# A change to a kernel

A Trainium2 kernel in Tile for eight cores. Each change is traced through the code before it is run; then its result is given, and at the end why.

## The inputs

From the reference program:

~~~python
D_MODEL = 1024
BATCH = 1
SEQ = 256
DEPTH = 2
N_HEADS = 4
HEAD_DIM = 64
V_DIM = 2 * HEAD_DIM
ATTN_QK = N_HEADS * 2 * HEAD_DIM
ATTN_V = N_HEADS * V_DIM
ROPE_THETA = 10000.0
Q_BLOCK = 128
CONV_CH = 512
CONV_K = 31
CONV_PAD = (CONV_K - 1) // 2
IN_SPLITS = (ATTN_QK, 2 * ATTN_QK, 2 * ATTN_QK + ATTN_V,
             2 * ATTN_QK + ATTN_V + 2 * CONV_CH)
IN_COLS = 2 * ATTN_QK + ATTN_V + 2 * CONV_CH + 2 * D_MODEL
D_FF = 2816
N_EXPERTS = 8
TOP_K = 2
D_EXPERT = 3584
N_DENSE = (DEPTH + 1) // 2
N_MOE = DEPTH // 2
PLE_DIM = 256
EPS = 1e-6
kernel_name = "hybrid_diffattn_conformer_moe_encoder"
_drawn_inputs = setup_float32
def setup_float32(seed: int = 0) -> dict:
    key = jax.random.key(0)
    ks = iter(jax.random.split(key, 40))
    def w(shape, fan_in):
        return jax.random.normal(next(ks), shape, jnp.float32) * (fan_in ** -0.5)
    def gain(shape):
        return 1.0 + 0.02 * jax.random.normal(next(ks), shape, jnp.float32)
    def bias(shape, scale=0.02):
        return scale * jax.random.normal(next(ks), shape, jnp.float32)
    return {
        "x": jax.random.normal(next(ks), (BATCH, SEQ, D_MODEL), jnp.float32),
        "p": jax.random.normal(next(ks), (DEPTH, BATCH, SEQ, PLE_DIM), jnp.float32),
        "g_mix": gain((DEPTH, D_MODEL)),
        "w_in": w((DEPTH, D_MODEL, IN_COLS), D_MODEL),
        "lam": 0.1 * jax.random.normal(next(ks), (DEPTH, 4, HEAD_DIM), jnp.float32),
        "g_subln": gain((DEPTH, V_DIM)),
        "w_attn_out": w((DEPTH, ATTN_V, D_MODEL), ATTN_V),
        "conv_w": w((DEPTH, CONV_K, CONV_CH), CONV_K),
        "conv_b": bias((DEPTH, CONV_CH)),
        "conv_ln_g": gain((DEPTH, CONV_CH)),
        "conv_ln_b": bias((DEPTH, CONV_CH)),
        "w_conv_out": w((DEPTH, CONV_CH, D_MODEL), CONV_CH),
        "w_o": w((DEPTH, D_MODEL, D_MODEL), D_MODEL),
        "g_ffn": gain((DEPTH, D_MODEL)),
        "w_ff_gu": w((N_DENSE, D_MODEL, 2 * D_FF), D_MODEL),
        "w_ff_down": w((N_DENSE, D_FF, D_MODEL), D_FF),
        "w_router": w((N_MOE, D_MODEL, N_EXPERTS), D_MODEL),
        "b_router": bias((N_MOE, N_EXPERTS), 0.01),
        "we_gu": w((N_MOE, N_EXPERTS, D_MODEL, 2 * D_EXPERT), D_MODEL),
        "we_down": w((N_MOE, N_EXPERTS, D_EXPERT, D_MODEL), D_EXPERT),
        "g_ple": gain((DEPTH, D_MODEL)),
        "w_ple_gate": w((DEPTH, D_MODEL, D_MODEL), D_MODEL),
        "w_ple_proj": w((DEPTH, PLE_DIM, D_MODEL), PLE_DIM),
        "g_final": gain((D_MODEL,)),
    }
def setup_float32(seed=0):
    import zlib
    import numpy as np
    out = dict(_drawn_inputs(seed))
    spreads = {}
    factors = {'g_subln': 12.343,
     'conv_ln_g': 5.968,
     'conv_ln_b': 13.487,
     'b_router': 39.6,
     'g_ple': 54.07,
     'g_final': 8.339,
     'g_ffn': 4.422}
    for name, (base, spread) in spreads.items():
        noise = np.random.default_rng([zlib.crc32(name.encode()), seed]).standard_normal(out[name].shape)
        drawn = base * np.exp(spread * noise) if base else spread * noise
        out[name] = __import__('jax').numpy.asarray(drawn.astype(out[name].dtype))
    for name, factor in factors.items():
        out[name] = (out[name] * factor).astype(out[name].dtype)
    return out
def setup_inputs():
    return {k: jnp.asarray(v).astype(jnp.bfloat16) for k, v in setup_float32(0).items()}
~~~

## The kernel

This version passes the check below. Parts that the changes do not touch are left out, as marked.

~~~python
import math
import numpy as np
import concourse.bass as bass
from concourse import mybir
F32, F16, BF, I32 = mybir.dt.float32, mybir.dt.float16, mybir.dt.bfloat16, mybir.dt.int32
AF, ALU, AX = mybir.ActivationFunctionType, mybir.AluOpType, mybir.AxisListType
RG = [list(range(8))]
EPS = 1e-6
KB = 1024
def input_shard_spec():
    A = ("core_a", "core_b", "hbm")
    return {
        "p": (None, None, A, None),
        "w_attn_out": (None, None, A),
        "w_conv_out": (None, None, A),
        "w_o": (None, A, None),
        "w_ff_down": (None, A, None),
        "we_gu": (None, ("core_a", "core_b"), None, None),
        "we_down": (None, ("core_a", "core_b"), "hbm", None),
        "conv_w": (None, None, ("core_a", "core_b")),
        "conv_b": (None, ("core_a", "core_b")),
    }
def _consts():
    ident = np.eye(128, dtype=np.float32)
    perm = np.zeros((128, 128), np.float32)
    for d in range(128):
        if d % 64 < 32:
            perm[d + 32, d] = -1.0
        else:
            perm[d - 32, d] = 1.0
    tri = np.triu(np.ones((128, 128), np.float32), 1)
# ... lines 32 to 37 left out
def kernel(tc, ins, outs):
# ... lines 39 to 49 left out
    with es:
# ... lines 51 to 57 left out
        def ps(shape, dt=F32, tag=None):
            if tag is None:
                tag = f"ps{bank[0] % bank[1]}"
                bank[0] += 1
            return pp.tile(shape, dt, name="ps", tag=tag)
        loads = []
        capk = [3000]
        def load(o, i):
# ... lines 66 to 72 left out
            if loads:
                tc.add_manual_dep(
# ... lines 75 to 81 left out
            for prev, nb in reversed(loads):
                tot += nb
                if tot > cap and prev is not ins_:
                    tc.add_manual_dep(
# ... lines 86 to 92 left out
        def mm(o, l, r, start=True, stop=True):
            return nc.tensor.matmul(o, lhsT=l, rhs=r, start=start, stop=stop)
        V, S, G = nc.vector, nc.scalar, nc.gpsimd
        def spin(n, dep):
            p0 = ps([128, 256])
            for j in range(n):
                mm(p0[0 : dep.shape[1]], dep, c16[:, 128:384] if dep.dtype == F16 else onesb2, j == 0, j == n - 1)
        def table(fn, dep):
            S.activation(warm[0:1, 0:1], dep, fn, scale=0.0)
        def rstd_from(s_, shape, bias, back=True):
            r = tp.tile(shape, F32, name="rt", tag="t")
            S.activation(r[:], s_, AF.Sqrt, bias=bias)
            if back:
                table(AF.Tanh, r[0:1, 0:1])
            y = tp.tile(shape, F32, name="ry", tag="t")
            V.reciprocal(y[:], r[:])
            return y
        x = ins["x"][0]
        x_sb = big.tile([128, 2, 1024], BF, name="x_sb", offset=64 * KB)
        c16 = cp.tile([128, 640], F16, name="c16")
        vrow = cp.tile([56, 128], BF, name="vrow")
        vrow2 = cp.tile([18, 128], BF, name="vrow2")
        warm = cp.tile([1, 8], F32, name="warm")
        V.memset(warm[:], 0.0)
        cwr = cp.tile([62, 128], BF, name="cwr")
        wrf = cp.tile([128, 8, 8], F32, name="wrf")
        lamr = big.tile([128, 512], BF, name="lamr", offset=74 * KB)
        gsr = cp.tile([128, 2, 128], BF, name="gsr")
        br = cp.tile([32, 8], BF, name="br")
        oh = cp.tile([128, 2, 8], F32, name="oh")
        prs = [wk.tile([32, 256], BF, name=f"pr{i}", tag=f"oo{i}") for i in range(2)]
        cs2 = cp.tile([128, 2, 384], F16, name="cs2")
        csv = cs_d.rearrange("p (t n) -> p t n", t=2)
        D = nc.sync.dma_start
# ... lines 127 to 133 left out
        def load_vecs_a():
            G.dma_start(out=vrow2[0:2, :], in_=ins["conv_b"][:, :])
            for nm, r0 in (("conv_ln_g", 2), ("conv_ln_b", 10)):
                G.dma_start(out=vrow2[r0 : r0 + 8, :], in_=ins[nm].rearrange("i (h p) -> (i h) p", p=128))
            G.dma_start(out=gsr[:].rearrange("p i e -> p (i e)"), in_=ins["g_subln"].rearrange("i e -> (i e)").partition_broadcast(128))
        def load_vecs_b():
            D(out=vrow[16:32, :], in_=ins["g_ffn"].rearrange("i (k p) -> (i k) p", p=128))
            D(out=vrow[32:48, :], in_=ins["g_ple"].rearrange("i (k p) -> (i k) p", p=128))
            D(out=vrow[48:56, :], in_=ins["g_final"].rearrange("(k p) -> k p", p=128))
            D(out=xo[:], in_=x[bass.ds(pid * 32, 32), :])
            for i in range(2):
                D(out=prs[i][:], in_=ins["p"][i, 0])
            D(out=br[:], in_=ins["b_router"][0].partition_broadcast(32))
            for e in range(2):
                D(out=oh[:, e, :], in_=oh_d[bass.ds(head * 2 + e, 1), :].rearrange("a e -> (a e)").partition_broadcast(128))
        xo = cp.tile([32, 1024], BF, name="xo", tag="row2k")
        W = [dict(), dict()]
        def pump(q, kb=None, gate=None):
            done = 0
            while kb is None or done < kb:
                nxt = next(q, None)
                if nxt is None:
                    return
                ins_ = load(*nxt)
                if gate is not None:
                    tc.add_manual_dep(
                        ins_.ins,
                        gate.ins.name,
                        mybir.DependencyInfo(mybir.DependencyClass.Sync, mybir.DependencyReason.DATA),
                        reason="gate",
                    )
                    gate = None
                done += loads[-1][1] // KB
        def chain(*gs):
            for g in gs:
                yield from g
        def load_mixer(i):
# ... lines 171 to 179 left out
            ):
                t = big.tile([128, 8, n], BF, name=f"{nm}{i}", offset=o)
                o += 16 * n
                c0 = 0
                for off, c in subs:
                    for k in range(0, 8, 4 if i else 8):
                        k1 = k + (4 if i else 8)
                        yield t[:, k:k1, c0 : c0 + c], win[:, k:k1, bass.ds(off, c)]
                    c0 += c
# ... lines 189 to 193 left out
            t = big.tile([128, 4, 128], BF, name=f"ao{i}", offset=o)
# ... lines 195 to 197 left out
            t = big.tile([128, 4, 128], BF, name=f"co{i}", offset=o)
# ... lines 199 to 201 left out
            t = big.tile([128, 1024], BF, name=f"wo{i}", offset=o)
            yield t[:], ins["w_o"][i]
            w["wo"] = t
        def load_ple(i, o):
            t = big.tile([128, 8, 1024], BF, name=f"plg{i}", offset=o)
            W[i]["plg"] = t
            v = ins["w_ple_gate"][i].rearrange("(k p) c -> p k c", p=128)
            for k in range(8):
                yield t[:, k, :], v[:, k, :]
            t = big.tile([128, 2, 1024], BF, name=f"plp{i}", offset=o + 16 * KB)
            for k in range(2):
                yield t[:, k, :], ins["w_ple_proj"][i, k * 128 : k * 128 + 128, :]
            W[i]["plp"] = t
# ... lines 215 to 217 left out
        fgu = big.tile([128, 8, 2, 352], BF, name="fgu", offset=100 * KB)
# ... lines 219 to 222 left out
        fdn = big.tile([128, 3, 1024], BF, name="fdn", offset=94 * KB)
# ... lines 224 to 227 left out
        E = [dict(gu=[], dn=[]) for _ in range(2)]
        base, dbase = (0, 84 * KB), (56 * KB, 28 * KB)
        def load_gu(e, c):
            t = big.tile([128, 8, 2, 256], BF, name=f"gu{e}_{c}", offset=base[e] + c * 8 * KB)
            E[e]["gu"].append(t)
            v = ins["we_gu"][0, e].rearrange("(k p) c -> p k c", p=128)
            for s in range(2):
                for k in range(0, 8, 4):
                    yield (
                        t[:, k : k + 4, s, :],
                        v[:, k : k + 4, bass.ds(qb * 1792 + s * 3584 + c * 256, 256)],
                    )
        def load_dn(e, c):
            t = big.tile([128, 2, 1024], BF, name=f"dn{e}_{c}", offset=dbase[e] + c * 4 * KB)
            E[e]["dn"].append(t)
            for k in range(2):
                r = c * 256 + k * 128
                yield t[:, k, :], ins["we_down"][0, e, r : r + 128, :]
        hT = [
            big.tile([128, 8, 8, 32], F16, name="hT0", offset=88 * KB),
            cp.tile([128, 8, 8, 32], F16, name="hT1", tag="hT1"),
        ]
        def xprep(fill):
            ssq = []
            for j in range(2):
                t = wk.tile([128, 1], F32, name=f"ssq{j}")
                junk = big.tile([128, 1024], F16, name=f"junk{j}", offset=(70 + 2 * j) * KB)
                if j:
# ... lines 256 to 258 left out
                    )
                else:
                    S.activation(junk[:], x_sb[:, j, :], AF.Square, scale=1.0 / 32, accum_out=t[:])
                ssq.append(t)
# ... lines 263 to 265 left out
            for j in range(2):
                rst = wk.tile([128, 1], F32, name=f"rst{j}")
                V.reciprocal(rst[:], ssq[j][:])
                dg = big.tile([128, 2, 128], F16, name=f"dg{j}", offset=68 * KB + j * 512)
# ... lines 270 to 279 left out
        def xevac(q):
            j, kk, p0 = xpp[q]
            V.tensor_tensor(
                hT[0][:, 4 * j : 4 * j + 4, kk * 4 : kk * 4 + 4, :].rearrange("p r k i -> p k r i"),
                p0[:].rearrange("p k (r i) -> p k r i", r=4),
                gmix(0)[:, kk * 4 : kk * 4 + 4].unsqueeze(2).unsqueeze(3).to_broadcast([128, 4, 4, 32]),
                ALU.mult,
            )
# ... lines 288 to 291 left out
        idb = cp.tile([128, 128], BF, name="idb")
        onesh = cp.tile([128, 2, 128], F16, name="onesh")
        onesb = cp.tile([128, 128], BF, name="onesb")
        onesf = cp.tile([128, 128], F32, name="onesf")
        onesl = cp.tile([128, 128], BF, name="onesl")
        onesb2 = onesb[:].unsqueeze(1).to_broadcast([128, 2, 128])
        epsc = cp.tile([128, 1], F32, name="epsc")
        V.memset(epsc[:], EPS)
        epsc2 = cp.tile([128, 1], F32, name="epsc2")
# ... lines 301 to 311 left out
        vec = cp.tile([128, 58], F32, name="vec")
        gfin = vec[:, 48:56]
        cw = cp.tile([128, 62], F32, name="cw")
        gsb = cp.tile([128, 2, 128], F32, name="gsb")
        lnh = cp.tile([128, 16], F32, name="lnh")
        lamp = big.tile([128, 4, 64], F32, name="lamp", offset=75 * KB)
        lams = cp.tile([128, 4], F32, name="lams")
        nlam = cp.tile([128, 2], F32, name="nlam")
        pT = cp.tile([128, 2, 2, 32], BF, name="pT")
        xT = cp.tile([128, 8, 32], F32, name="xT")
        def make_diag(i):
            diag = sp.tile([128, 32, 128], BF, name=f"diag{i}", offset=0)
            G.tensor_tensor(
                diag[:, 0:31, :],
                idb[:].unsqueeze(1).to_broadcast([128, 31, 128]),
                cw[:, i * 31 : i * 31 + 31].unsqueeze(2).to_broadcast([128, 31, 128]),
                ALU.mult,
            )
            return diag
        ET = mybir.EngineType
# ... lines 332 to 354 left out
        def late_vecs():
            p0 = ps([128, 18], BF)
            nc.tensor.transpose(p0[:], vrow2[:], idb[0:18, 0:18])
            V.tensor_copy(vec[:, 56:58], p0[:, 0:2])
            V.tensor_scalar(lnh[:], p0[:, 2:18], 0.5, None, ALU.mult)
# ... lines 360 to 375 left out
        def norm_begin(g, sq, xg, p0):
            def post(h):
                S.activation(hv(sq, h), hv(xT, h), AF.Square)
                V.tensor_tensor(hv(xg, h), hv(xT, h), gb(g, h), ALU.mult)
                for k in range(4 * h, 4 * h + 4):
                    mm(p0[:], onesb[:], sq[:, k, :], k == 0, k == 7)
            return post
        def norm_tiles():
            return (
                tp.tile([128, 8, 32], BF, name="nsq", tag="t"),
                tp.tile([128, 8, 32], F32, name="nxg", tag="t"),
                ps([128, 32]),
            )
        def norm_end(sq, xg, p0, d, n_spin):
            spin(4, sq[:, 0:4, :].rearrange("p k i -> p (k i)"))
            r = rstd_from(p0[:], [128, 32], epsc[:])
            g_ = V.tensor_tensor(d[:], xg[:], r[:].unsqueeze(1).to_broadcast([128, 8, 32]), ALU.mult)
            spin(n_spin, d[:, 0:4, :].rearrange("p k i -> p (k i)"))
            return g_
        def mixer(i, cc, B, sems, late=lambda: None, late2=lambda: None, feed=lambda *a: None):
# ... lines 396 to 403 left out
            qk = big.tile([128, 384], F16, name=f"qk{i}", offset=146432)
# ... lines 405 to 412 left out
            t1 = big.tile([128, 384], F32, name=f"t1{i}", offset=143360)
            t2 = big.tile([128, 384], F32, name=f"t2{i}", offset=144896)
            qkr = big.tile([128, 384], F16, name=f"qkr{i}", offset=147200)
            zp = wk.tile([128, 208], F16, name="zp", tag="zp")
            V.memset(zp[:], 0.0)
            sg = tp.tile([128, 160], F32, name="sg", tag="t")
# ... lines 419 to 445 left out
            nmx = wk.tile([128, 2], F32, name="nmx", tag="nmx")
            pe = big.tile([128, 2, 256], F32, name=f"pe{i}", offset=148 * KB)
            sm = wk.tile([128, 2], F32, name="sm", tag="sm")
# ... lines 449 to 457 left out
            vt = big.tile([128, 256], F16, name=f"vt{i}", offset=143360)
# ... lines 459 to 462 left out
            v_sb = wk.tile([128, 2, 128], F16, name="v_sb", tag="v_sb")
# ... lines 464 to 468 left out
            rc = wk.tile([128, 1], F32, name="rc", tag="rc")
            V.reciprocal(rc[:], sm[:, 1:2])
            es_ = wk.tile([128, 1], F32, name="es", tag="es")
            V.scalar_tensor_tensor(es_[:], sm[:, 0:1], EPS, sm[:, 0:1], ALU.mult, ALU.mult)
            V.scalar_tensor_tensor(rc[:], rc[:], nlam[:, i : i + 1], sm[:, 0:1], ALU.mult, ALU.mult)
            a = wk.tile([128, 256], F16, name="a", tag="a")
# ... lines 475 to 479 left out
            cn = wk.tile([128, 4, 32], F32, name="cn", tag="cn")
            V.tensor_tensor(cn[:], cvw, bc(pmu[:]), ALU.subtract)
            aT = wk.tile([128, 2, 128], F16, name="aT", tag="aT")
            V.tensor_copy(aT[:], pat[:])
            csq = tp.tile([128, 4, 32], BF, name="csq", tag="t")
# ... lines 485 to 491 left out
            osq = tp.tile([128, 128], BF, name="osq", tag="t")
            oss = wk.tile([128, 1], F32, name="oss", tag="oss")
            S.activation(osq[:], po[:], AF.Square, scale=128.0**-0.5, accum_out=oss[:])
            rt = wk.tile([128, 1], F32, name="so", tag="so")
            S.activation(rt[:], oss[:], AF.Sqrt, bias=es_[:])
            ro = wk.tile([128, 1], F32, name="ro", tag="ro")
# ... lines 498 to 500 left out
            on = wk.tile([128, 128], F16, name="on", tag="on")
# ... lines 502 to 507 left out
            ct = wk.tile([128, 4, 32], F32, name="ct", tag="ct")
# ... lines 509 to 517 left out
            for s in range(2):
# ... lines 519 to 521 left out
                t = tp.tile([128, 256], F32, name="sgt", tag="t")
                ins_ = S.activation(t[:], pgt[:], AF.Tanh, scale=0.5)
                tc.add_manual_dep(
# ... lines 525 to 540 left out
            for q in range(4):
# ... lines 542 to 547 left out
                if q < 2:
                    S.activation(dst, src, AF.Copy, scale=0.5)
                else:
                    g_ = V.tensor_scalar(dst, src, 0.5, None, ALU.mult)
            feed(3, g_)
            spin(9, B["y"][:, 0:128])
            reduce_parts(cc, pt, B["yr"], sems[3:5])
        def halves():
            return [wk.tile([128, 8, 4, 32], F16, name=f"part_{h}", tag=f"part{h}") for h in range(2)]
        def reduce_parts(cc, pt, rr, sems):
            table(AF.Sqrt, pt[0][0:1, 0, 3, 0:1])
            incs = []
            for h in range(2):
                incs.append(
                    cc.remote_dma_broadcast_einops(
                        rr[:, h], pt[h][:], remote_sem=sems[h], rearrange="R p S k i -> S p R k i"
                    )
                )
            for h in range(2):
                cc.wait_inc(sems[h], incs[h], acquire=[rr[:, h]])
        def mixer_bufs(i):
            B = {}
            B["or"] = big.tile([128, 8, 128], F16, name=f"or{i}", offset=130 * KB)
            B["zr"] = big.tile([128, 8, 4, 32], F16, name=f"zr{i}", offset=132 * KB)
            B["yr"] = big.tile([128, 2, 8, 4, 32], F16, name=f"yr{i}", offset=134 * KB)
            B["cvr"] = cp.tile([128, 4, 2, 32], F16, name=f"cvr{i}", tag="Bcvr")
            B["cv"] = cp.tile([128, 2, 4, 32], F16, name=f"cv{i}", tag="Bcv")
            B["z"] = cp.tile([128, 4, 32], F16, name=f"z{i}", tag="Bz")
            B["o"] = cp.tile([128, 128], F16, name=f"o{i}", tag="Bo")
            B["y"] = cp.tile([128, 256], F16, name=f"y{i}", tag="By")
            return B
        def outs_of(B):
            return [B[k][:] for k in ("or", "zr", "yr", "cvr")]
        hv = lambda t, h: t[:, 4 * h : 4 * h + 4, :]
        gb = lambda g, h: g[:, 4 * h : 4 * h + 4].unsqueeze(2).to_broadcast([128, 4, 32])
        def fold(rr, post):
            for h in range(2):
                p0 = ps([128, 4, 32])
                for r in range(8):
                    mm(p0[:], idf, rr[:, h, r], r == 0, r == 7)
                V.tensor_tensor(hv(xT, h), hv(xT, h), p0[:], ALU.add)
                post(h)
        def ple(i, rr, post2):
            w = W[i]
            ppw = ps([128, 8, 32])
            def proj():
                for m in range(8):
                    for k in range(2):
                        mm(ppw[:, m, :], w["plp"][:, k, m * 128 : m * 128 + 128], pT[:, i, k, :], k == 0, k == 1)
            if i == 0:
                proj()
            hp = wk.tile([128, 8, 32], F16, name="hp", tag="hp")
            sq = tp.tile([128, 8, 32], BF, name="nsq", tag="t")
            p0 = ps([128, 32])
            p1 = [ps([128, 4, 32]), ps([128, 4, 32])]
            th = [tp.tile([128, 4, 32], F32, name="pth", tag="t") for h in range(2)]
            tg = [tp.tile([128, 4, 32], F32, name="ptg", tag="t") for h in range(2)]
            def post(h):
                S.activation(hv(sq, h), hv(xT, h), AF.Square)
                V.scalar_tensor_tensor(hv(hp, h), hv(xT, h), 1.0 / 16, gb(gple(i), h), ALU.mult, ALU.mult)
            with tc.manual_schedule(engines={ET.PE, ET.DVE, ET.Activation}):
                fold(rr, post)
                for k in range(4):
                    mm(p0[:], onesb[:], sq[:, k, :], k == 0, False)
                for h in range(2):
                    for m in range(8):
                        for k in range(4 * h, 4 * h + 4):
                            mm(
                                p1[m // 4][:, m % 4, :],
                                w["plg"][:, k, m * 128 : m * 128 + 128],
                                hp[:, k, :],
                                k == 0 and m % 4 == 0,
                                k == 7 and m % 4 == 3,
                            )
                    if h == 0:
                        for k in range(4, 8):
                            mm(p0[:], onesb[:], sq[:, k, :], False, k == 7)
                r = rstd_from(p0[:], [128, 32], epsc[:], False)
                if i:
                    proj()
                spin(12, hp[:, 4:8, :].rearrange("p k i -> p (k i)"))
                for h in range(2):
                    V.tensor_tensor(th[h][:], p1[h][:], r[:].unsqueeze(1).to_broadcast([128, 4, 32]), ALU.mult)
                    S.activation(th[h][:], th[h][:], AF.Tanh, scale=8.0)
                for h in range(2):
                    V.scalar_tensor_tensor(tg[h][:], th[h][:], 1.0, hv(ppw, h), ALU.add, ALU.mult)
                for h in range(2):
                    V.scalar_tensor_tensor(hv(xT, h), tg[h][:], 0.5, hv(xT, h), ALU.mult, ALU.add)
                post2()
        B0 = mixer_bufs(0)
        hf = big.tile([128, 8, 8, 32], F16, name="hf", offset=84 * KB)
        rr0 = big.tile([128, 2, 8, 4, 32], F16, name="rr0", offset=60 * KB)
        hs = cp.tile([128, 8, 32], F16, name="hs", tag="hs")
        hs1 = cp.tile([128, 8, 32], F16, name="hs1", tag="hs")
        with tc.collective(replica_groups=RG, shared_outs=outs_of(B0) + [hf[:], rr0[:], hT[1][:]], sems=9) as cc:
            sm_ = cc.sems
            mixer(
                0,
                cc,
                B0,
                sm_,
                late=late_vecs,
                late2=late_prep,
                feed=lambda n, g: pump(q_ple, (0, 0, 1100, 1300)[n], g),
            )
            nt = norm_tiles()
            fold(B0["yr"], norm_begin(gffn(0), *nt))
            g_ = norm_end(*nt, hs, 13)
            pump(q_ple, None, g_)
            pump(q_gu0, 2900, g_)
            inc = cc.remote_dma_broadcast_einops(hf[:], hs[:], remote_sem=sm_[5], repeat="R p k i -> S p R k i")
            cc.wait_inc(sm_[5], inc, acquire=[hf[:]])
            act = wk.tile([128, 3, 256], F16, name="fact", tag="fact")
            for f, n in ((0, 128), (1, 128), (2, 96)):
                pgu = []
                for s in range(2):
                    p0 = ps([128, 256])
                    for k in range(8):
                        mm(p0[0:n], fgu[:, k, s, f * 128 : f * 128 + n], hf[:, :, k, :], k == 0, k == 7)
                    pgu.append(p0)
                th = tp.tile([128, 256], F32, name="fth", tag="t")
                S.activation(th[0:n], pgu[0][0:n], AF.Tanh, scale=0.5)
                V.scalar_tensor_tensor(th[0:n], th[0:n], 1.0, pgu[0][0:n], ALU.add, ALU.mult)
                V.scalar_tensor_tensor(act[0:n, f, :], th[0:n], 0.5, pgu[1][0:n], ALU.mult, ALU.mult)
            pt = halves()
            for m in range(8):
                p0 = ps([128, 256])
                for f, n in ((0, 128), (1, 128), (2, 96)):
                    mm(p0[:], fdn[0:n, f, m * 128 : m * 128 + 128], act[0:n, f, :], f == 0, f == 2)
                g_ = (V.tensor_copy if m // 4 else S.copy)(
                    pt[m // 4][:, :, m % 4, :], p0[:].rearrange("p (s i) -> p s i", s=8)
                )
            pump(q_m1, 3100, g_)
            reduce_parts(cc, pt, rr0, sm_[6:8])
            nt = norm_tiles()
            def post0():
                sq, xg, pn = nt
                for h in range(2):
                    V.tensor_tensor(hv(sq, h), hv(xT, h), hv(xT, h), ALU.mult)
                V.tensor_tensor(xg[:], xT[:], gmix(1).unsqueeze(2).to_broadcast([128, 8, 32]), ALU.mult)
                for k in range(8):
                    mm(pn[:], onesb[:], sq[:, k, :], k == 0, k == 7)
            ple(0, rr0, post0)
            g_ = norm_end(*nt, hs1, 13)
            pump(q_m1, None, g_)
            pump(q_gu0, 1400, g_)
            inc = cc.remote_dma_broadcast_einops(hT[1][:], hs1[:], remote_sem=sm_[8], repeat="R p k i -> S p R k i")
            cc.wait_inc(sm_[8], inc, acquire=[hT[1][:]])
        diag[1] = make_diag(1)
        B1 = mixer_bufs(1)
        htk = cp.tile([128, 2, 1024], F16, name="htk")
        LG = cp.tile([128, 2, 8], F32, name="LG")
        hsf = cp.tile([128, 8, 32], F32, name="hsf")
        hs2 = cp.tile([128, 8, 32], F16, name="hs2", tag="hs")
        hto = cp.tile([32, 1024], F16, name="hto", tag="row2k")
        lgo = cp.tile([32, 8], F32, name="lgo")
        with tc.collective(replica_groups=RG, shared_outs=outs_of(B1) + [htk[:], LG[:]], sems=7) as cc:
            sm_ = cc.sems
            mixer(1, cc, B1, sm_, feed=lambda n, g: pump(q_gu0, (0, 900, 1200, 1100)[n], g))
            sq = tp.tile([128, 8, 32], BF, name="nsq", tag="t")
            pn, pl = ps([32, 1]), ps([32, 8])
            def post(h):
                S.activation(hv(sq, h), hv(xT, h), AF.Square)
                V.tensor_tensor(hv(hsf, h), hv(xT, h), gb(gffn(1), h), ALU.mult)
                for k in range(4 * h, 4 * h + 4):
                    mm(pn[:], sq[:, k, :], onesb[:, 0:1], k == 0, k == 7)
                for k in range(4 * h, 4 * h + 4):
                    mm(pl[:], hsf[:, k, :], wrf[:, k, :], k == 0, k == 7)
            fold(B1["yr"], post)
            rn = wk.tile([32, 1], F32, name="rn1")
            S.activation(rn[:], pn[:], AF.Sqrt, bias=epsc[0:32, :])
            V.tensor_scalar(hs2[:], hsf[:], 1.0 / 16, None, ALU.mult)
            rf = wk.tile([32, 1], F32, name="rf1")
            V.reciprocal(rf[:], rn[:])
            V.scalar_tensor_tensor(lgo[:], pl[:], rf[:], br[:], ALU.mult, ALU.add)
            rg = wk.tile([32, 1], F32, name="rg1")
            V.tensor_scalar(rg[:], rf[:], 16.0, None, ALU.mult)
            inc = cc.remote_dma_broadcast_einops(
                LG[:], lgo[:], remote_sem=sm_[5], repeat="R (a b) f -> S (R a) b f", sizes={"b": 2}
            )
            cc.wait_inc(sm_[5], inc, acquire=[LG[:]])
            p0, p1 = ps([32, 512], F16), ps([32, 512], F16)
            for k in range(8):
                nc.tensor.transpose((p1 if k // 4 else p0)[:, k % 4 * 128 : k % 4 * 128 + 128], hs2[:, k, :], idf)
            S.activation(hto[:, 0:512], p0[:], AF.Copy, scale=rg[:])
            table(AF.Tanh, hto[0:1, 0:1])
            g_ = V.tensor_scalar(hto[:, 512:1024], p1[:], rg[:], None, ALU.mult)
            capk[0] = 2200
            pump(q_gu0, None, g_)
            pump(chain(*(load_gu(1, c) for c in range(7))), None, g_)
            spin(8, hs2[:, 0:4, :].rearrange("p k i -> p (k i)"))
            inc = cc.remote_dma_broadcast_einops(
                htk[:], hto[:], remote_sem=sm_[6], repeat="R (a b) f -> S (R a) b f", sizes={"b": 2}
            )
            cc.wait_inc(sm_[6], inc, acquire=[htk[:]])
        mx8 = wk.tile([128, 2, 8], F32, name="mx8")
        lo = wk.tile([128, 2, 2], F32, name="lo")
        tmp8 = wk.tile([128, 2, 2, 8], F32, name="tmp8")
        V.tensor_tensor(
            tmp8[:],
            LG[:].unsqueeze(2).to_broadcast([128, 2, 2, 8]),
            oh[:].unsqueeze(1).to_broadcast([128, 2, 2, 8]),
            ALU.mult,
        )
        for b in range(2):
            V.max(out=mx8[:, b, :], in_=LG[:, b, :])
        V.tensor_reduce(lo[:], tmp8[:], AX.X, ALU.add)
        v1, v2 = mx8[:, :, 0], mx8[:, :, 1]
        mk16 = wk.tile([128, 2, 2], F16, name="mk16")
        V.tensor_tensor(mk16[:], lo[:], v2.unsqueeze(2).to_broadcast([128, 2, 2]), ALU.is_ge)
        msk = wk.tile([128, 2, 2], F32, name="msk")
        V.tensor_tensor(msk[:], lo[:], v2.unsqueeze(2).to_broadcast([128, 2, 2]), ALU.is_ge)
        pcn = ps([1, 2])
        for b in range(2):
            mm(pcn[:], onesh[:, 1, 0:1], mk16[:, b, :], b == 0, b == 1)
        pps = ps([128, 2, 2])
        mm(pps[:, 0, :], tri, mk16[:, 0, :])
        mm(pps[:, 1, :], tri, mk16[:, 1, :], True, False)
        mm(pps[:, 1, :], onesh[:, 0, :], mk16[:, 0, :], False, True)
        spin(6, mk16[:, 0, :])
        ccf = wk.tile([1, 2], F32, name="ccf")
        V.tensor_scalar(ccf[:], pcn[:], 1.0 / 16, -17.0 / 32, ALU.max, ALU.add)
        cci = wk.tile([1, 2], I32, name="cci")
        V.tensor_copy(cci[:], ccf[:])
        pos = wk.tile([128, 2, 2], F32, name="pos")
        V.tensor_copy(pos[:], pps[:])
        ENG = (mybir.EngineType.PE, mybir.EngineType.Activation, mybir.EngineType.DVE)
        cls = []
        for e in range(2):
            v = nc.values_load(cci[0:1, e : e + 1], engines=ENG, min_val=0, max_val=15)
            cls.append({g: v for g in ENG})
        sel = [[None] * 2 for _ in range(2)]
        for e in range(2):
            for b in range(2):
                t = wk.tile([128, 256], F16, name=f"sel{e}{b}")
                s_op = V.tensor_scalar(t[:], iota, pos[:, b, e : e + 1], msk[:, b, e : e + 1], ALU.is_equal, ALU.mult)
                sel[e][b] = t
        def after_sel(op):
            tc.add_manual_dep(
                op.ins,
                s_op.ins.name,
                mybir.DependencyInfo(mybir.DependencyClass.NoSync, mybir.DependencyReason.SCHED_ONLY),
                reason="order",
            )
        dd = wk.tile([128, 2], F32, name="dd")
        after_sel(V.tensor_tensor(dd[:], v2, v1, ALU.subtract))
        S.activation(dd[:], dd[:], AF.Exp)
        wt = wk.tile([128, 2, 2], F32, name="wt")
        after_sel(V.tensor_tensor(wt[:], lo[:], v1.unsqueeze(2).to_broadcast([128, 2, 2]), ALU.subtract))
        S.activation(wt[:], wt[:], AF.Exp)
        V.tensor_scalar(dd[:], dd[:], 1.0, None, ALU.add)
        V.reciprocal(dd[:], dd[:])
        V.tensor_tensor(wt[:], wt[:], dd[:].unsqueeze(2).to_broadcast([128, 2, 2]), ALU.mult)
        V.tensor_tensor(wt[:], wt[:], msk[:], ALU.mult)
        bank[1] = 4
        ysb = [big.tile([128, 2, 512], F16, name=f"ysb{h}", offset=(147 + 2 * h) * KB) for h in range(2)]
        for h in range(2):
            after_sel(V.memset(ysb[h][:], 0.0))
        xgs = [
            cp.tile([128, 8, 256], F16, name="xg0", tag="hT1"),
            sp.tile([128, 8, 256], F16, name="xg1", offset=4 * KB),
        ]
        swTs = [wk.tile([128, 2, 2, 128], F16, name=f"swT{e}") for e in range(2)]
        selw = [[wk.tile([128, 256], F16, name=f"selw{e}{b}", tag=("a", "aT", "v_sb", "selw")[2 * e + b]) for b in range(2)] for e in range(2)]
        def scatter_weights(e):
            for b in range(2):
                p0 = ps([128, 2, 128], F16)
                for st in range(2):
                    nc.tensor.transpose(p0[:, st, :], selw[e][b][:, st * 128 : st * 128 + 128], idf)
                S.copy(swTs[e][:, :, b, :], p0[:])
        def gather(e):
            for k in range(0, 8, 2):
                p0 = ps([128, 2, 256])
                for j in range(2):
                    for b in range(2):
                        mm(p0[:, j, :], htk[:, b, (k + j) * 128 : (k + j) * 128 + 128], sel[e][b][:], b == 0, b == 1)
                (S.copy if k % 4 else V.tensor_copy)(xgs[e][:, k : k + 2, :], p0[:])
        def expert(e, N):
            xg = xgs[e]
            NS = (N + 127) // 128
            gu, dn = E[e]["gu"], E[e]["dn"]
            act = big.tile([128, 14, N], F16, name=f"eact{e}_{N}", offset=140 * KB)
            B = min(7, 256 // N)
            for f in range(0, 14, B):
                nb = min(B, 14 - f)
                p0 = ps([128, 2, nb, N])
                for j in range(nb):
                    for s in range(2):
                        for k in range(8):
                            c = (f + j) % 2 * 128
                            mm(p0[:, s, j, :], gu[(f + j) // 2][:, k, s, c : c + 128], xg[:, k, 0:N], k == 0, k == 7)
                th = tp.tile([128, nb, N], F32, name="eth", tag="t")
                S.activation(th[:], p0[:, 0], AF.Tanh, scale=0.5)
                V.scalar_tensor_tensor(th[:], th[:], 1.0, p0[:, 0], ALU.add, ALU.mult)
                V.scalar_tensor_tensor(act[:, f : f + nb, :], th[:], 0.5, p0[:, 1], ALU.mult, ALU.mult)
                if f == 0:
                    scatter_weights(e)
                    if e == 0:
                        gather(1)
            rows = [min(128, N - st * 128) for st in range(NS)]
            if N % 128 in (0, 96, 112):
                po = [[ps([r, 512]) for hh in range(2)] for r in rows]
                for f in range(14):
                    for st in range(NS):
                        for hh in range(2):
                            mm(
                                po[st][hh][:],
                                act[:, f, st * 128 : st * 128 + rows[st]],
                                dn[f // 2][:, f % 2, hh * 512 : hh * 512 + 512],
                                f == 0,
                                f == 13,
                            )
                for st in range(NS):
                    for hh in range(2):
                        (S.copy if hh else V.tensor_copy)(
                            ysb[hh][0 : rows[st], st, :], po[st][hh][:]
                        )
                if e:
                    table(AF.Sqrt, ysb[0][0:1, NS - 1, 0:1])
                    scatter(e, 0, NS, rows)
                    scatter(e, 1, NS, rows)
            else:
                yT = [sp.tile([128, 4, N], F16, name=f"yT{e}_{N}_{h}", offset=h * 2 * KB) for h in range(2)]
                po = [ps([128, 2, N]) for q in range(4)]
                f1 = 10 if N > 128 else 12
                def down(f, m):
                    mm(
                        po[m // 2][:, m % 2, :],
                        dn[f // 2][:, f % 2, m * 128 : m * 128 + 128],
                        act[:, f, :],
                        f == 0 and m % 2 == 0,
                        f == 13 and m % 2 == 1,
                    )
                def turn(hh):
                    for st in range(NS):
                        p0 = ps([rows[st], 512], F16)
                        for m in range(4):
                            nc.tensor.transpose(
                                p0[:, m * 128 : m * 128 + 128], yT[hh][:, m, st * 128 : st * 128 + rows[st]], idf
                            )
                        (S.copy if st else V.tensor_copy)(ysb[hh][0 : rows[st], st, :], p0[:])
                for f in range(f1):
                    for m in range(8):
                        down(f, m)
                for q in range(4):
                    for f in range(f1, 14):
                        for j in range(2):
                            down(f, 2 * q + j)
                    (S.copy if q % 2 else V.tensor_copy)(yT[q // 2][:, q % 2 * 2 : q % 2 * 2 + 2, :], po[q][:])
                    if q == 2:
                        turn(0)
                if e:
                    scatter(e, 0, NS, rows)
                turn(1)
                if e:
                    table(AF.Sqrt, ysb[1][0:1, NS - 1, 0:1])
                    scatter(e, 1, NS, rows)
        def scatter(e, h, NS, rows):
            for m in range(4 * h, 4 * h + 4):
                for st in range(NS):
                    mm(
                        yacc[m // 2][:, m % 2, :],
                        ysb[h][0 : rows[st], st, m % 4 * 128 : m % 4 * 128 + 128],
                        swTs[e][0 : rows[st], st, :, :],
                        e == 0 and st == 0 and m % 2 == 0,
                        e == 1 and st == NS - 1 and m % 2 == 1,
                    )
                for j in (m - 1, m) if e and m % 2 else ():
                    (S.copy if h else V.tensor_copy)(
                        pt[h][:, :, j % 4, :].rearrange("p s (a b) -> p b s a", b=2),
                        yacc[j // 2][:, j % 2, :].rearrange("p (b s a) -> p b s a", b=2, s=8),
                    )
        gather(0)
        for e in range(2):
            for b in range(2):
                V.tensor_scalar(selw[e][b][:], sel[e][b][:], wt[:, b, e : e + 1], None, ALU.mult)
        yacc = [ps([128, 2, 256], tag=f"ps{4 + j}") for j in range(4)]
        for c in tc.Switch(cls[0], 16):
            expert(0, 16 * (c + 1))
        pump(chain(*(load_dn(1, c) for c in range(7)), load_ple(1, 0)))
        for h in range(2):
            scatter(0, h, 2, (128, 128))
        pt = halves()
        for c in tc.Switch(cls[1], 16):
            expert(1, 16 * (c + 1))
        bank[1] = 8
        rr1 = big.tile([128, 2, 8, 4, 32], F16, name="rr1", offset=20 * KB)
        og = big.tile([128, 2, 2, 512], BF, name="og", offset=24 * KB)
        oo = [wk.tile([32, 512], BF, name=f"oo{h}", tag=f"oo{h}") for h in range(2)]
        hfin = cp.tile([128, 8, 32], F16, name="hfin")
        with tc.collective(replica_groups=RG, shared_outs=[rr1[:], og[:]], sems=4) as cc:
            sm_ = cc.sems
            reduce_parts(cc, pt, rr1, sm_[0:2])
            sq = tp.tile([128, 8, 32], BF, name="nsq", tag="t")
            pn = ps([32, 1])
            pf = [ps([32, 512], F16), ps([32, 512], F16)]
            def post2():
                for h in range(2):
                    V.tensor_tensor(hv(sq, h), hv(xT, h), hv(xT, h), ALU.mult)
                for h in range(2):
                    V.scalar_tensor_tensor(hv(hfin, h), hv(xT, h), 1.0 / 16, gb(gfin, h), ALU.mult, ALU.mult)
                for k in range(8):
                    mm(pn[:], sq[:, k, :], onesb[:, 0:1], k == 0, k == 7)
                for k in range(8):
                    nc.tensor.transpose(pf[k // 4][:, k % 4 * 128 : k % 4 * 128 + 128], hfin[:, k, :], idf)
            ple(1, rr1, post2)
            rn = wk.tile([32, 1], F32, name="rn")
            S.activation(rn[:], pn[:], AF.Sqrt, scale=1.0 / 256, bias=epsc2[0:32, :])
            rf = wk.tile([32, 1], F32, name="rf")
            V.reciprocal(rf[:], rn[:])
            V.tensor_scalar(oo[1][:], pf[1][:], rf[:], None, ALU.mult)
            S.activation(oo[0][:], pf[0][:], AF.Copy, scale=rf[:])
            incs = []
            for h in range(2):
                incs.append(
                    cc.remote_dma_broadcast_einops(
                        og[:, h], oo[h][:], remote_sem=sm_[2 + h], repeat="R (a b) f -> S (R a) b f", sizes={"b": 2}
                    )
                )
            for h in range(2):
                cc.wait_inc(sm_[2 + h], incs[h], acquire=[og[:, h]])
        for h in range(2):
            (nc.scalar if h else nc.sync).dma_start(
                out=out[0].rearrange("(p b) (h f) -> p h b f", b=2, h=2)[:, h], in_=og[:, h]
            )
~~~

## The check

Each version is built for the chip and then run in the instruction-level simulator with its race detector on. The run must end, and the outputs must be finite and agree with the reference within bounds. A version can fail by a data race, a semaphore race, a deadlock, NaN or inf, wrong values, a read of memory that it has not written, or a refusal by the build. The simulator fills memory that was never written with NaN and refuses most reads of bytes that still belong to an earlier tile. Tile gives a tile its slot at its first write; tiles of one tag take their slots in the order in which the code first writes them, while other ready work may be reordered; a deadlock over slots is found when the kernel is built.

## Change 1, to the kernel above

~~~diff
--- before.py
+++ after.py
@@ -801,8 +801,6 @@
         V.tensor_tensor(wt[:], wt[:], msk[:], ALU.mult)
         bank[1] = 4
         ysb = [big.tile([128, 2, 512], F16, name=f"ysb{h}", offset=(147 + 2 * h) * KB) for h in range(2)]
-        for h in range(2):
-            after_sel(V.memset(ysb[h][:], 0.0))
         xgs = [
             cp.tile([128, 8, 256], F16, name="xg0", tag="hT1"),
             sp.tile([128, 8, 256], F16, name="xg1", offset=4 * KB),
@@ -840,10 +838,8 @@
                 S.activation(th[:], p0[:, 0], AF.Tanh, scale=0.5)
                 V.scalar_tensor_tensor(th[:], th[:], 1.0, p0[:, 0], ALU.add, ALU.mult)
                 V.scalar_tensor_tensor(act[:, f : f + nb, :], th[:], 0.5, p0[:, 1], ALU.mult, ALU.mult)
-                if f == 0:
+                if f == (0 if B > 4 else 3 * B):
                     scatter_weights(e)
-                    if e == 0:
-                        gather(1)
             rows = [min(128, N - st * 128) for st in range(NS)]
             if N % 128 in (0, 96, 112):
                 po = [[ps([r, 512]) for hh in range(2)] for r in rows]
@@ -864,8 +860,8 @@
                         )
                 if e:
                     table(AF.Sqrt, ysb[0][0:1, NS - 1, 0:1])
-                    scatter(e, 0, NS, rows)
-                    scatter(e, 1, NS, rows)
+                scatter(e, 0, NS, rows)
+                scatter(e, 1, NS, rows)
             else:
                 yT = [sp.tile([128, 4, N], F16, name=f"yT{e}_{N}_{h}", offset=h * 2 * KB) for h in range(2)]
                 po = [ps([128, 2, N]) for q in range(4)]
@@ -894,14 +890,12 @@
                         for j in range(2):
                             down(f, 2 * q + j)
                     (S.copy if q % 2 else V.tensor_copy)(yT[q // 2][:, q % 2 * 2 : q % 2 * 2 + 2, :], po[q][:])
-                    if q == 2:
-                        turn(0)
-                if e:
-                    scatter(e, 0, NS, rows)
+                turn(0)
                 turn(1)
                 if e:
                     table(AF.Sqrt, ysb[1][0:1, NS - 1, 0:1])
-                    scatter(e, 1, NS, rows)
+                scatter(e, 0, NS, rows)
+                scatter(e, 1, NS, rows)
         def scatter(e, h, NS, rows):
             for m in range(4 * h, 4 * h + 4):
                 for st in range(NS):
@@ -925,8 +919,7 @@
         for c in tc.Switch(cls[0], 16):
             expert(0, 16 * (c + 1))
         pump(chain(*(load_dn(1, c) for c in range(7)), load_ple(1, 0)))
-        for h in range(2):
-            scatter(0, h, 2, (128, 128))
+        gather(1)
         pt = halves()
         for c in tc.Switch(cls[1], 16):
             expert(1, 16 * (c + 1))
~~~

### Trace

1. The hunks, in order.
   - Hunk 1 drops the two `after_sel(V.memset(ysb[h][:], 0.0))` writes. `ysb0` lies at 147 to 149 KB and `ysb1` at 149 to 151 KB of `big`.
   - Hunk 2 moves `scatter_weights(e)` from `f == 0` to `f == (0 if B > 4 else 3 * B)` and takes `gather(1)` out of expert 0.
   - Hunk 3 makes the two `scatter` calls of the `N % 128 in (0, 96, 112)` branch unconditional, so they also run for e = 0 on `yacc` (tags ps4 to ps7).
   - Hunk 4 moves `turn(0)` after the q loop and makes both scatters of the `else` branch run for either e, after both turns.
   - Hunk 5 removes `scatter(0, h, 2, (128, 128))` after the first Switch and puts `gather(1)` there (tags ps0 to ps3, `xgs[1]`).

2. Does the memset removal leave a read of unwritten `ysb`? The wide reader was `scatter(0, h, 2, (128, 128))`, which read all 128 rows of both st values. It is gone. The remaining readers are `ysb[h][0 : rows[st], st, ...]` in `scatter`, with NS and rows taken from the same case, and `table(AF.Sqrt, ysb[..][0:1, NS - 1, 0:1])`.
   - N = 16: rows = [16]. `turn` writes `ysb[hh][0:16, 0, :]`, and `scatter` reads [0:16, 0].
   - N = 144: rows = [128, 16]. The writes are [0:128, 0] and [0:16, 1], and the reads are the same.
   - N = 256: rows = [128, 128], written by the `po[st][hh]` copies, each 512 wide.
   In each case `ysb[0 : rows[st], st]` is written over the full 512 columns before it is read.

3. Does every case reach the new `scatter_weights` condition exactly once? B is `min(7, 256 // N)`.
   - N = 16, 32: B = 7, f = 0, 7, hit at 0.
   - N = 48: B = 5, f = 0, 5, 10, hit at 0.
   - N = 64: B = 4, f = 0, 4, 8, 12, hit at 12.
   - N = 80: B = 3, f = 0, 3, 6, 9, 12, hit at 9.
   - N = 96, 112, 128: B = 2, hit at 6.
   - N = 144 to 256: B = 1, hit at 3.
   Every class writes `swTs[e]` once, over all st and b, ahead of its `scatter`. For N = 64 that is the last f trip, still before the down phase.

4. Does reading only N rows for expert 0 drop tokens? The class comes from `ccf`, which is max(pcn, 1/16) − 17/32 converted to an integer. If `pcn` is the count divided by 16 (the `onesh` fill is left out, but the 1/16 floor fits it), a count of 16 gives 0.469 and class 0, while 17 gives 0.531 and class 1 with rounding to nearest. Expert 1 already scatters with exactly these `NS, rows`, and its `gu` matmul reads only `xg[:, k, 0:N]`. Slots at or beyond the count have an all-zero `sel` column, so the dropped rows only ever added zero. The sum is unchanged.

5. Are the accumulation flags still right with expert 0 scattering inside a case? Start is `e == 0 and st == 0 and m % 2 == 0`.
   - NS = 1: m = 0 starts bank ps4. m = 1 has no start and lands on clear bits in columns 256 to 511, so it overwrites.
   - NS = 2: m = 0 st = 0 starts, st = 1 adds; m = 1 st = 0 overwrites, st = 1 adds.
   - m = 6, 7 do the same on ps7.
   The Trainium skill's PSUM page says a starting matmul clears the bits of the whole bank on the quadrants written, and that a later one without it overwrites where the bit is clear. The output is 128 partitions, so all four quadrants are cleared. Expert 1 has no start and adds to the set bits. Its stop falls at `st == NS - 1 and m % 2 == 1`, before the evacuation. No matmul of the intervening `gather(1)` touches ps4 to ps7, since `bank[1] = 4`.

6. Can a row tile collide in a `yacc` bank? With N = 144 the st = 1 matmul has K = 16 and st = 0 has K = 128. Both operands begin at partition 0, so the row position is the same; the skill's collision warning for two TensorE writes concerns different row tiles. TensorE matmuls also complete in program order. Nothing here collides.

7. Does the PSUM rotation stay free of a cycle? With the counter at c on entering the `else` branch, `po[0..3]` take tags c to c+3 mod 4, which is all four banks. `turn(0)` now follows all four `yT` evacuations. Its tiles for NS = 2 take c and c+1, and `turn(1)` takes c+2 and c+3. Each needs the `po` of its own bank released, whose last reader is the copy to `yT` above. In the other branch at N = 256, `po` fills four banks and is read by the `ysb` copies; `scatter` asks for no new ps tile. `scatter_weights` at f = 3B takes two tiles between finished f trips: the next `p0` waits only for a transpose copy that depends on `selw`, written before the Switch. No wait points forward.

8. What about `yacc` and `ysb` now being first written inside a case? `yacc` is created before the Switch under ps4 to ps7, and its first write becomes the matmul of the N = 16 case. The same shape existed for `swTs[0]` and for `xgs[1]` (an `sp` tile over the old `diag` bytes): first written in a case and read after the Switch. The bytes of `ysb` overlap `pe1` at 148 to 150 KB. Mixer 1 finishes with `pe1` before `htk` is exchanged, so its accesses feed everything that reaches the Switch. Whichever case runs writes `yacc` itself with a start, so no case relies on another's write.

9. Does the moved `gather(1)` meet its data? It reads `htk` and `sel[1][b]`. Both are written before the Switch, and nothing printed overwrites them in between. It writes `xgs[1]` at 4 to 8 KB of `sp`; `yT` occupies 0 to 4 KB, at most 4 × 208 × 2 = 1664 bytes per half. It covers all eight k in four trips (k = 0, 2, 4, 6), unconditionally, before expert 1 reads `xg[:, k, 0:N]`.

10. Names and reuse. `scatter` is defined before the Switch calls it. For e = 0 its evacuation loop is over `()`, so `pt`, assigned later by `halves()`, is not touched. Expert 1 rewrites `ysb` after expert 0's scatter has read it, an ordering Tile derives from the accesses. For e = 1 in the `else` branch, `table(AF.Sqrt, ysb[1]...)` follows `turn(1)`, which writes that element; the copies into `pt` come after and need no particular table. The pump of `load_dn(1)` and `load_ple(1, 0)` still follows the Switch, after expert 0's last reads of `gu`.

11. Weighing. No fault was found on any class. The riskiest new access is expert 0's partial-row read of `ysb`, now without a zero fill. It is closed by `ysb[hh][0 : rows[st], st, :]` being written in the same case with the same `rows` that `scatter` receives. The remaining doubt is the first write of `yacc` inside a case, for which `swTs` and the old `xgs[1]` give the pattern. The forecast is that the version will pass.

Verdict before the run: it passes the check (chance of passing: 89 in 100).

### Result

The version passed the check.

## Why change 1 passed

A near version read memory that it had not written, or went out of bounds:

~~~text
concourse.bass_interp.WorkerFailure: Worker process crashed during simulation: 3 (exit code 1), 4 (exit code 1)
Worker 3 raised RuntimeError: Attempt to read data for sbuf tensor swT0_1520 (id: 218) accessed memory that's uninitialized
(The other workers' errors are in this exception's `raised`, and on stderr.)
~~~

From that version to this one:

~~~diff
--- before.py
+++ after.py
@@ -839,5 +839,5 @@
                 V.scalar_tensor_tensor(th[:], th[:], 1.0, p0[:, 0], ALU.add, ALU.mult)
                 V.scalar_tensor_tensor(act[:, f : f + nb, :], th[:], 0.5, p0[:, 1], ALU.mult, ALU.mult)
-                if f == (0 if B == 7 else 3 * B):
+                if f == (0 if B > 4 else 3 * B):
                     scatter_weights(e)
             rows = [min(128, N - st * 128) for st in range(NS)]
~~~

The change makes `scatter_weights(e)` run once per case under a condition that depends on N, and lets expert 0 read `swTs[0]` and `ysb` inside the case. The easiest break is a class whose f loop never meets the condition, which leaves `swTs[e]` unwritten when `scatter` reads it.

With `B = min(7, 256 // N)` and `for f in range(0, 14, B)`, only N = 48 gives B = 5, so f is 0, 5, 10. The near version tested `f == (0 if B == 7 else 3 * B)`: it asks for 15, which is not below 14, so the call is skipped. The message, an uninitialized read of `swT0_1520`, the tile that `name=f"swT{e}"` gives for e = 0, fits that. The class of the failing workers is not printed, but of the sixteen classes the two conditions differ only for B = 5 and all the others are hit under both, so only N = 48 can have left the tile unwritten.

`f == (0 if B > 4 else 3 * B)` sends B = 5 to f = 0. For B = 4, 3, 2, 1 it asks for 12, 9, 6, 3, all visited.

The other risk, the dropped zero fill of `ysb`, is closed because `scatter` gets the `NS, rows` with which the same case wrote `ysb`. The deciding rule comes from the code's arithmetic and the message.

On a chip. No chip run of this version is shown, and a pass in the simulator leaves that open.

The trace in hindsight. The forecast was right. Step 3 decided it: it listed N = 48 as f = 0, 5, 10, hit at 0, and recounting all sixteen classes gives one hit each. Step 2 closes the zero-fill risk.

Step 9 is right in "at most 4 × 208 × 2 = 1664 bytes per half". The largest N in the `else` branch is 208, because 224, 240 and 256 have N % 128 of 96, 112 and 0, so the product is right; but the reserved half is 2 KB, and `yT` writes end at 2048 + 1664 = 3712, so "`yT` occupies 0 to 4 KB" overstates the bytes written. The conclusion stands.

Step 7 is false in "the next `p0` waits only for a transpose copy". With four tags, the trips f = 0 to 3B take c to c+3 and `scatter_weights` takes c and c+1, so the next `p0` takes c+2, the bank of the trip f = 2B, and waits for that trip's reads. Those come earlier in the code, so its conclusion that no wait points forward stands.

Step 4 rested on the left-out `onesh` fill. The pass settles the doubt about `yacc` first written inside a case, for the classes that ran.

To carry over. When a once-only write inside a strided loop is moved to a computed index, list for every case the indices that the loop visits and check that the index is among them before the first reader.
